# A change to a kernel

A Trainium2 kernel in raw Bass. Each change is traced through the code before it is run; then its result is given, and at the end why.

## The inputs

From the reference program:

~~~python
D_MODEL = 2048
BATCH = 1
SEQ = 512
DEPTH = 1
N_MIXERS = 2
NSA_HEADS = 16
NSA_GROUPS = 4
NSA_HEAD_DIM = 128
NSA_REP = NSA_HEADS // NSA_GROUPS
CMP_LEN = 32
CMP_STRIDE = 16
SEL_BLOCK = 64
N_SELECT = 16
WINDOW = 512
Q_BLOCK = 128
NSA_IN = NSA_HEADS * NSA_HEAD_DIM + 6 * NSA_GROUPS * NSA_HEAD_DIM + 3 * NSA_HEADS
ML_HEADS = 8
ML_V_DIM = D_MODEL // ML_HEADS
ML_QK_DIM = ML_V_DIM // 2
ML_CHUNK = 64
ML_IN = 2 * ML_HEADS * ML_QK_DIM + 2 * ML_HEADS * ML_V_DIM + 2 * ML_HEADS
D_FF = -(-8 * D_MODEL // (3 * 256)) * 256
EPS = 1e-6
NEG_INIT = -1e30
kernel_name = 'hybrid_nsa_mlstm_swiglu_trunk'
_drawn_inputs = setup_inputs
def setup_inputs(seed: int = 0) -> dict:
    key = jax.random.key(seed)
    ks = jax.random.split(key, 24)
    n_nsa = sum(1 for i in range(DEPTH) if i % N_MIXERS == 0)
    n_ml = sum(1 for i in range(DEPTH) if i % N_MIXERS == 1)
    dh = NSA_HEAD_DIM
    f32 = jnp.float32
    def nrm(k, shape, scale):
        return jax.random.normal(k, shape, f32) * scale
    f_bias = jnp.linspace(3.0, 6.0, ML_HEADS, dtype=f32)
    b_if = jnp.concatenate([nrm(ks[14], (n_ml, ML_HEADS), 0.1),
                            f_bias[None, :] + nrm(ks[15], (n_ml, ML_HEADS), 0.1)], axis=-1)
    return {
        'x': nrm(ks[0], (BATCH, SEQ, D_MODEL), 1.0),
        'norm_mix_g': 1.0 + nrm(ks[1], (DEPTH, D_MODEL), 0.02),
        'norm_ffn_g': 1.0 + nrm(ks[2], (DEPTH, D_MODEL), 0.02),
        'nsa_w_in': nrm(ks[3], (n_nsa, D_MODEL, NSA_IN), D_MODEL ** -0.5),
        'nsa_b_gate': nrm(ks[4], (n_nsa, 3 * NSA_HEADS), 0.1),
        'nsa_q_norm_g': 1.0 + nrm(ks[5], (n_nsa, dh), 0.02),
        'nsa_k_norm_g': 1.0 + nrm(ks[6], (n_nsa, 3, dh), 0.02),
        'nsa_cmp_pos': nrm(ks[7], (n_nsa, 2, CMP_LEN, dh), 0.1),
        'nsa_cmp_w1': nrm(ks[8], (n_nsa, 2, CMP_LEN * dh, dh), (CMP_LEN * dh) ** -0.5),
        'nsa_cmp_b1': nrm(ks[9], (n_nsa, 2, dh), 0.02),
        'nsa_cmp_w2': nrm(ks[10], (n_nsa, 2, dh, dh), dh ** -0.5),
        'nsa_w_out': nrm(ks[11], (n_nsa, NSA_HEADS * dh, D_MODEL), (NSA_HEADS * dh) ** -0.5),
        'ml_w_in': nrm(ks[12], (n_ml, D_MODEL, ML_IN), D_MODEL ** -0.5),
        'ml_b_if': b_if,
        'ml_out_norm_g': 1.0 + nrm(ks[13], (n_ml, ML_HEADS * ML_V_DIM), 0.02),
        'ml_w_out': nrm(ks[16], (n_ml, ML_HEADS * ML_V_DIM, D_MODEL), (ML_HEADS * ML_V_DIM) ** -0.5),
        'ffn_w_gate': nrm(ks[17], (DEPTH, D_MODEL, D_FF), D_MODEL ** -0.5),
        'ffn_w_up': nrm(ks[18], (DEPTH, D_MODEL, D_FF), D_MODEL ** -0.5),
        'ffn_w_down': nrm(ks[19], (DEPTH, D_FF, D_MODEL), D_FF ** -0.5),
    }
def setup_inputs(seed=0):
    import zlib
    import numpy as np
    out = dict(_drawn_inputs(seed))
    spreads = {}
    factors = {'norm_mix_g': 8.0,
     'norm_ffn_g': 3.832,
     'nsa_b_gate': 7.011,
     'nsa_q_norm_g': 8.0,
     'nsa_k_norm_g': 8.0,
     'nsa_cmp_b1': 8.0}
    for name, (base, spread) in spreads.items():
        noise = np.random.default_rng([zlib.crc32(name.encode()), seed]).standard_normal(out[name].shape)
        drawn = base * np.exp(spread * noise) if base else spread * noise
        out[name] = __import__('jax').numpy.asarray(drawn.astype(out[name].dtype))
    for name, factor in factors.items():
        out[name] = (out[name] * factor).astype(out[name].dtype)
    return out
~~~

## The kernel

This version passes the check below. Parts that the changes do not touch are left out, as marked.

~~~python
import concourse.bass as bass
from concourse import mybir
from contextlib import ExitStack
P = 128
S, D = 512, 2048
HEADS, GROUPS, DH = 16, 4, 128
REP = HEADS // GROUPS
CMP_LEN, CMP_STRIDE = 32, 16
N_CMP = (S - CMP_LEN) // CMP_STRIDE + 1
CPAD = 32
SEL_BLOCK, N_SELECT, WINDOW = 64, 16, 512
D_FF = 5632
EPS = 1e-6
MASKED = -2.0 ** 100
FLOOR = -2.0 ** 66
TT = S // P
KD = D // P
# ... lines 18 to 22 left out
RAW, RING = 2, 4
CMP_UNITS = 12
T0 = 2 * CMP_UNITS
P0, P_UNITS = T0 + 2, 16
A0 = P0 + GROUPS * P_UNITS
B0 = A0 + 24
F0, F_UNITS = B0 + 8, 24
# ... lines 30 to 43 stand in the diff
    ACT, ALU, AX = mybir.ActivationFunctionType, mybir.AluOpType, mybir.AxisListType
    NC4 = N_CMP * GROUPS
    ctx = ExitStack()
    with ctx:
        def sb(name, shape, dt=f32):
            return ctx.enter_context(nc.sbuf_tensor(name, shape, dt))
        def over(name, shape, at, dt=f32):
            return nc.alloc_sbuf_tensor_at(name, shape, dt, offset=at)
        def sem(name):
            return ctx.enter_context(nc.semaphore(name))
        hTh, hTl = sb("hTh", [P, KD, S], f32r), sb("hTl", [P, KD, S], f32r)
# ... lines 55 to 57 left out
        ot = x_rows[:, :, :].rearrange("p t d -> p (t d)").rearrange("p (h s) -> p h s", s=S)
        x2 = x_rows
        q_at = nc.sbuf_base
        qh, ql = sb("qh", [P, REP, S], f32r), sb("ql", [P, REP, S], f32r)
        kh, kl = sb("kh", [P, 2, S], f32r), sb("kl", [P, 2, S], f32r)
        vh, vl = sb("vh", [P, TT, 2 * DH], f32r), sb("vl", [P, TT, 2 * DH], f32r)
# ... lines 64 to 66 left out
        h_rows = over("h_rows", [P, 2, TT, 512], q_at)
        mTh, mTl = over("mTh", [P, 4, S], q_at + 16 * 1024, f32r), over("mTl", [P, 4, S], q_at + 24 * 1024, f32r)
        stage_at = nc.sbuf_base
        kst, vst = sb("kst", [P, 2, S]), sb("vst", [P, 2, S])
# ... lines 71 to 77 stand in the diff
        ident, ident16 = sb("ident", [P, P]), sb("ident16", [P, P], bf16)
        inv128 = sb("inv128", [P, P])
# ... lines 80 to 96 stand in the diff
        rqs, rqn = sb("rqs", [P, REP * TT]), sb("rqn", [P, REP * TT])
        krr = sb("krr", [P, 8])
        ss, rr = sb("ss", [P, 16]), sb("rr", [P, 4])
        cmx, csum = sb("cmx", [P, REP * TT]), sb("csum", [P, REP * TT])
        nmax, nb, sums, wgt = (sb(n, [P, 2]) for n in ("nmax", "nb", "sums", "wgt"))
        ps = ctx.enter_context(nc.psum_tensor("ps", [P, 8, S], f32))
        def bank(b):
            return ps[:, b, :]
# ... lines 105 to 107 left out
        x2_loaded = sem("x2_loaded")
        raw_loaded = [sem(f"raw_loaded{i}") for i in range(RAW)]
        hi_ready, lo_ready, units_used = sem("hi_ready"), sem("lo_ready"), sem("units_used")
# ... lines 111 to 121 left out
        vst_ready, ksq_ready, kst_ready, ksum_done = sem("vst_ready"), sem("ksq_ready"), sem("kst_ready"), sem("ksum_done")
        k_den, k_root, kdiag_ready, kb_done, k_norm = (sem(n) for n in ("k_den", "k_root", "kdiag_ready", "kb_done", "k_norm"))
        q_hi, q_lo, qsq_ready, qsum_done = sem("q_hi"), sem("q_lo"), sem("qsq_ready"), sem("qsum_done")
        q_den, rqn_ready, k_hi, k_lo, v_hi, v_lo = (sem(n) for n in ("q_den", "rqn_ready", "k_hi", "k_lo", "v_hi", "v_lo"))
        group_ready, cs_done, cs_ready, c_exp, pc_ready = (sem(n) for n in ("group_ready", "cs_done", "cs_ready", "c_exp", "pc_ready"))
        trc_done, ptc_ready = sem("trc_done"), sem("ptc_ready")
        s_done, nb_ready, exp_done, p_ready = sem("s_done"), sem("nb_ready"), sem("exp_done"), sem("p_ready")
        tr_done, pt_hi, pt_lo, pv_done, o_ready = (sem(n) for n in ("tr_done", "pt_hi", "pt_lo", "pv_done", "o_ready"))
        ot_hi, ot_lo, own_hi, own_lo = sem("ot_hi"), sem("ot_lo"), sem("own_hi"), sem("own_lo")
        x2a_added, x2b_added, x2_sq = sem("x2a_added"), sem("x2b_added"), sem("x2_sq")
# ... lines 132 to 138 left out
        w_up_v = w_up[0].rearrange("(q k p) c -> q p k c", k=4, p=P)
        w1_v = cmp_w1[0].rearrange("t (j l p) c -> t j p l c", l=8, p=P)
        w_out_v = w_out[0].rearrange("(q k p) c -> q p k c", k=4, p=P)
# ... lines 142 to 149 stand in the diff
            def done(self, ins):
                ins.then_inc(vector_done, 1)
                self.local += 1
            def settle(self):
                wait(self.eng, vector_done, self.base + self.local, self.per, self.i)
            def enter(self, i, per):
                self.base += self.local
                self.local, self.per, self.i = 0, per, i
            def leave(self, turns):
# ... lines 159 to 164 stand in the diff
            def unit(n, halves, per=0, i=0):
                if n >= RAW:
                    wait(sp, lo_ready, n - RAW + 1, per, i)
                for dst, src in halves:
                    sp.dma_start(dst, src).then_inc(raw_loaded[n % RAW], 16)
            def k_halves(n, src, k):
                dst = raw[:, n % RAW, :].rearrange("p (k c) -> p k c", k=k)
                return [(dst[:, a:a + k // 2, :], src[:, a:a + k // 2, :]) for a in (0, k // 2)]
            def column_halves(n, src_a, src_b):
                dst = raw[:, n % RAW, :].rearrange("p (k c) -> p k c", k=4)
# ... lines 175 to 229 left out
        def _(pool):
            pool.dma_start(rows[0:64, :], cmp_pos[0].rearrange("t l d -> (t l) d")).then_inc(rows_loaded, 16)
            pool.dma_start(rows[64:66, :], cmp_b1[0]).then_inc(rows_loaded, 16)
            pool.dma_start(rows[66:67, :], q_g).then_inc(rows_loaded, 16)
            pool.dma_start(rows[67:70, :], k_g[0]).then_inc(rows_loaded, 16)
            pool.memset(ident[:, :], 0.0).then_inc(zeroed, 1)
            pool.memset(causal[:, :], 0.0).then_inc(zeroed, 1)
            pool.memset(causal_cmp[:, :, :], 0.0).then_inc(zeroed, 1)
            pool.memset(inv128[:, :], 1.0 / P).then_inc(zeroed, 1)
            pool.memset(neg_half[:, :], -0.5).then_inc(zeroed, 1)
            pool.memset(kch[:, :, :].bitcast(f32), 0.0).then_inc(zeroed, 1)
            pool.memset(kcl[:, :, :].bitcast(f32), 0.0).then_inc(zeroed, 1)
# ... lines 242 to 247 left out
            pool.affine_select(out=causal_cmp[:, :, :], in_=causal_cmp[:, :, :], compare_op=ALU.is_ge,
                               fill=MASKED, base=-(CMP_LEN - 1), pattern=[[P, TT], [-CMP_STRIDE, CPAD]],
                               channel_multiplier=1).then_inc(consts_ready, 1)
            pool.dma_start(bgate[:, :], b_gate.to_broadcast([P, NG])).then_inc(bgate_loaded, 16)
            pool.dma_start(w2[:, :, :], cmp_w2[0].rearrange("t p d -> p t d")).then_inc(w2_loaded, 16)
            def inverse_root(ap, done):
                n, m = ap.shape
                pool.tensor_tensor(ap, ap, neg_half[0:n, 0:1].to_broadcast([n, m]), ALU.pow).then_inc(done, 1)
            for t in range(TT):
                pool.wait_ge(rms_den, t + 1)
                inverse_root(rr[:, t:t + 1], rms_root)
            pool.wait_ge(kc_den, 1)
            inverse_root(krr[0:NC4, 0:1], kc_root)
# ... lines 261 to 268 stand in the diff
            pool.wait_ge(ot_lo, OWN // 2)
            pool.dma_start(x2[:, :, :], x[0].rearrange("(t p) d -> p t d", p=P)).then_inc(x2_loaded, 16)
            pool.dma_start(gain_row[:, :], ffn_g.to_broadcast([P, D])).then_inc(gain2_loaded, 16)
# ... lines 272 to 274 left out
        def _(act):
            def copy(dst, src):
                return nc.scalar.activation(dst, src, ACT.Copy)
            def square(dst, src):
                return nc.scalar.activation(dst, src, ACT.Square)
            def split(n, per=0, i=0):
                wait(act, raw_loaded[n % RAW], 32 * (n // RAW + 1), 32 * per // RAW, i)
                if n >= RING:
                    wait(act, units_used, n - RING + 1, per, i)
                copy(wh[:, n % RING, :], raw[:, n % RAW, :]).then_inc(hi_ready, 1)
# ... lines 285 to 327 left out
            def values_out(per, i, p):
                wait(act, units_used, P0 + 4, per, i)
                for b in range(2):
                    copy(vst[:, b, :], bank(6 + b)).then_inc(vst_ready, 1)
            def keys_out(per, i, p):
                wait(act, units_used, P0 + 8, per, i)
                for b in range(2):
                    square(sq[:, b, :], bank(6 + b)).then_inc(ksq_ready, 1)
            def queries_out(per, i, p, h0):
                wait(act, units_used, P0 + 12 + 2 * h0, per, i)
                if h0 == 0:
                    wait(act, kb_done, 2, 2, p)
                else:
                    wait(act, qsum_done, 1, 2, p)
                for h in (h0, h0 + 1):
                    copy(qh[:, h, :], bank(6 + h - h0)).then_inc(q_hi, 1)
                    square(sq[:, h - h0, :], bank(6 + h - h0)).then_inc(qsq_ready, 1)
            def keys_split(p):
                wait(act, k_norm, 2, 2, p)
                copy(kh[:, :, :], kst[:, :, :]).then_inc(k_hi, 1)
            def values_split(p):
                wait(act, vst_ready, 2, 2, p)
                copy(vh[:, :, :].rearrange("p t c -> p (t c)"), vst[:, :, :].rearrange("p a s -> p (a s)"))\
                    .then_inc(v_hi, 1)
            for u in range(P_UNITS):
# ... lines 353 to 356 left out
                if u == 11:
                    queries_out(0, 0, 0, 0)
                if u == 15:
                    queries_out(0, 0, 0, 2)
                split(P0 + u + RING)
# ... lines 362 to 408 stand in the diff
                        if j == K_AT:
# ... lines 410 to 425 stand in the diff
                    copy(hTh[:, 4 * c + kk, :], bank(kk + 4 * (c == 3))).then_inc(h2T_hi, 1)
            for c in range(4):
                split(B0 + 2 * c + RING)
                split(B0 + 2 * c + 1 + RING)
# ... lines 430 to 438 left out
            def slab(s, last):
                for j in range(F_UNITS):
# ... lines 441 to 445 left out
                    if j in (7, 15):
                        for c in range(2):
                            wait(act, m_ready, (j - 7) // 4 + c + 1, 4, s)
                            copy(mTh[:, (j - 7) // 4 + c, :], ffn_work[:, 2 + c, :]).then_inc(m_hi, 1)
# ... lines 450 to 455 left out
        def _(dve):
            own = Own(dve)
            def lo(dst, src, hi, done):
                nc.vector.tensor_tensor(dst, src, hi.bitcast(f32), ALU.subtract).then_inc(done, 1)
            def split(n, per=0, i=0):
                wait(dve, hi_ready, n + 1, per, i)
                lo(wl[:, n % RING, :], raw[:, n % RAW, :], wh[:, n % RING, :], lo_ready)
# ... lines 463 to 560 left out
            def keys_norm(p, b):
                wait(dve, kst_ready, 2, 2, p)
                wait(dve, kb_done, b + 1, 2, p)
                nc.vector.tensor_tensor(kst[:, b, :], kst[:, b, :], bank(0), ALU.mult).then_inc(k_norm, 1)
            def queries_out(p, h0):
                for h in (h0, h0 + 1):
                    wait(dve, qsq_ready, h + 1, 4, p)
                    lo(ql[:, h, :], bank(6 + h - h0), qh[:, h, :], q_lo)
            def queries_den(p, h0):
                wait(dve, qsum_done, h0 // 2 + 1, 2, p)
                at = slice(h0 * TT, (h0 + 2) * TT)
                nc.vector.tensor_scalar(rqn[:, at], bank(0)[:, at], EPS, float(DH), ALU.add, ALU.mult)\
                    .then_inc(q_den, 1)
# ... lines 574 to 576 left out
            def values_split(p):
                wait(dve, v_hi, 1, 1, p)
                lo(vl[:, :, :].rearrange("p t c -> p (t c)"), vst[:, :, :].rearrange("p a s -> p (a s)"),
                   vh[:, :, :].rearrange("p t c -> p (t c)"), v_lo)
            for u in range(P_UNITS):
# ... lines 582 to 592 left out
                if u == 13:
                    queries_den(0, 0)
                if u == 15:
                    queries_out(0, 2)
# ... lines 597 to 632 stand in the diff
                    wait(dve, c_exp, 1, 1, g)
                    own.done(nc.vector.reduce_sum(csum[:, :], pc[:, :, :], axis=AX.X))
                    own.settle()
                    own.done(nc.vector.tensor_scalar_max(csum[:, :], csum[:, :], 1e-30))
# ... lines 637 to 640 left out
                    own.done(nc.vector.tensor_tensor(csum[:, :].rearrange("p (h t) -> p h t", h=REP),
                                                     csum[:, :].rearrange("p (h t) -> p h t", h=REP),
                                                     gate3[:, :, :, 0], ALU.mult))
# ... lines 644 to 657 stand in the diff
                    own.settle()
# ... lines 659 to 672 stand in the diff
                    if i <= STEPS:
                        weigh(i - 1)
                    if i == 1:
                        compressed_weigh()
                    if i % 8 == 1 and i < STEPS:
                        wait(dve, trc_done, i // 8 + 1, REP, g)
# ... lines 679 to 704 stand in the diff
                        keys_den(g + 1)
                    if j == KSUM_AT:
                        keys_diag(g + 1)
                    if j == KB_AT - 1:
                        keys_norm(g + 1, 0)
                    if j == KB2_AT - 1:
                        keys_norm(g + 1, 1)
                    if j == Q_AT:
# ... lines 713 to 730 stand in the diff
                    dve.wait_ge(units_used, B0 + u + 1)
                    for b in range(2):
                        at = x2[:, 2 * b:2 * b + 2, u * 256:(u + 1) * 256]
                        nc.vector.tensor_tensor(at, at, bank(4 + 2 * half + b).rearrange("p (t c) -> p t c", t=2),
                                                ALU.add).then_inc(x2b_added, 1)
# ... lines 736 to 741 left out
                nc.vector.tensor_tensor(h_rows[:, c % 2, :, :], x2[:, :, c * 512:(c + 1) * 512],
                                        gain_row[:, c * 512:(c + 1) * 512].rearrange("p (a d) -> p a d", a=1)
                                        .to_broadcast([P, TT, 512]), ALU.mult).then_inc(h2_ready, 1)
# ... lines 745 to 755 left out
            nc.vector.tensor_scalar(rr[:, :], rr[:, :], P ** -2.0, None, ALU.mult).then_inc(r2_den, 1)
# ... lines 757 to 799 left out
        def _(pe):
            def mm(out_, a, b, start=False, stop=False):
                return nc.tensor.matmul(out_, a, b, start=start, stop=stop, skip_group_check=True)
            def mm3(out_, a, b, start, stop):
                mm(out_, a[0], b[0], start=start)
                mm(out_, a[0], b[1])
                return mm(out_, a[1], b[0], stop=stop)
# ... lines 807 to 843 left out
            for ty in range(2):
                for j in range(CMP_UNITS):
# ... lines 846 to 850 left out
                    else:
# ... lines 852 to 856 left out
                        for ll in range(8):
                            l = 8 * (j - 8) + ll
                            o, e = l % CMP_STRIDE, l // CMP_STRIDE
                            at = slice(ll * P, (ll + 1) * P)
# ... lines 861 to 864 left out
                        last.then_inc(units_used, 1)
# ... lines 866 to 870 left out
                    if n == CMP_UNITS + 2:
                        pe.wait_ge(kc_sq, 1)
                        mm(bank(7)[0:NC4, 0:1], sq[:, 0, 0:NC4], inv128[:, 0:1], True, True).then_inc(kcsum_done, 1)
                    if n == CMP_UNITS + 6:
                        pe.wait_ge(kc_diag, 1)
                        mm(bank(7)[:, 0:NC4], inv128[0:NC4, :], sq[0:NC4, 0, 0:NC4], True, True).then_inc(kcb_done, 1)
            for q in range(2):
                n = T0 + q
                arrive(n)
                for kk in range(8):
                    k, at = 8 * q + kk, slice(kk * P, (kk + 1) * P)
                    last = mm3(bank(5), (wh[:, n % RING, at], wl[:, n % RING, at]), (hTh[:, k, :], hTl[:, k, :]),
                               k == 0, k == KD - 1)
                last.then_inc(units_used, 1)
            pe.wait_ge(gelu_done, 2)
            pe.wait_ge(kc_raw, 1)
            for grp in range(GROUPS):
                last = mm(bank(6)[0:N_CMP, grp * DH:(grp + 1) * DH], hdn[:, 1, :, grp], w2[:, 1, :], True, True)
            last.then_inc(vc_done, 1)
            def proj_half(u, half, per, i, p):
# ... lines 891 to 902 stand in the diff
                    columns_half(n, u % 4, half, 6 + half)
            def keys_sums(p):
                wait(pe, ksq_ready, 2, 2, p)
# ... lines 906 to 915 left out
            def queries_sums(p, h0):
                wait(pe, qsq_ready, h0 + 2, 4, p)
                if h0:
                    wait(pe, q_den, 1, 2, p)
                for h in (h0, h0 + 1):
                    for t in range(TT):
                        last = mm(bank(0)[:, h * TT + t:h * TT + t + 1], sq[:, h - h0, t * P:(t + 1) * P],
                                  inv128[:, 0:1], True, True)
                last.then_inc(qsum_done, 1)
            for u in range(P_UNITS):
# ... lines 926 to 938 left out
                    keys_bcast(0, 0)
                if u == 10:
                    keys_bcast(0, 1)
# ... lines 942 to 983 stand in the diff
                    c, q = u // 3, u % 3
                    if half == 0:
                        arrive(A0 + u)
                        if c == 0:
                            pe.wait_ge(ot_lo, 2 * q + 2)
                    if q == 0 and c:
# ... lines 990 to 999 stand in the diff
                        h = i // 8
                        wait(pe, pc_ready, 1, 1, g)
                        if h:
                            wait(pe, ptc_ready, h, REP, g)
# ... lines 1004 to 1011 left out
                    wait(pe, p_ready, i + 1, STEPS, g)
                    if i >= 2:
                        wait(pe, pt_lo, i - 1, STEPS, g)
                    for k in range(t + 1):
                        ks = slice(k * P, (k + 1) * P)
                        last = nc.tensor.transpose(bank(4 + i % 2)[:, ks], pbuf[:, i % 2, ks], ident[:, :])
# ... lines 1018 to 1046 stand in the diff
                    pe.wait_ge(h2T_lo, 4 * c)
                if c == 3:
                    pe.wait_ge(x2b_added, 16)
                for kk in range(4):
# ... lines 1051 to 1054 left out
            pe.wait_ge(own_lo, REP)
            pe.wait_ge(x2a_added, 16)
            for c in range(8):
# ... lines 1058 to 1060 left out
                for half in range(2):
                    bk = 4 + 2 * (c % 2) + half
                    for tt in range(2):
                        for kk in range(4):
                            k, at = OWN + kk, slice(kk * 256, (kk + 1) * 256)
                            ts = slice((2 * half + tt) * P, (2 * half + tt + 1) * P)
# ... lines 1067 to 1069 left out
                last.then_inc(units_used, 1)
# ... lines 1071 to 1081 left out
            def slab(s):
                for j in range(F_UNITS):
# ... lines 1084 to 1103 left out
                    for t in range(TT):
                        for kk in range(2):
                            k, at, ts = 2 * q + kk, slice(kk * 512, (kk + 1) * 512), slice(t * P, (t + 1) * P)
                            last = mm3(bank(4 * (c % 2) + t), (mTh[:, k, ts], mTl[:, k, ts]),
                                       (wh[:, n % RING, at], wl[:, n % RING, at]), k == 0, k == 3)
                    last.then_inc(units_used, 1)
# ... lines 1110 to 1116 stand in the diff
def kernel(**inputs):
    import numpy as _np
    import concourse.bacc as _bacc
# ... lines 1120 to 1134 left out
~~~

## The check

Each version is built for the chip and then run in the instruction-level simulator with its race detector on. The run must end, and the outputs must be finite and agree with the reference within bounds. A version can fail by a data race, a semaphore race, a deadlock, NaN or inf, wrong values, a read of memory that it has not written, or a refusal by the build. The simulator fills memory that was never written with NaN and refuses most reads of bytes that still belong to an earlier tile.

## Change 1, to the kernel above

~~~diff
--- before.py
+++ after.py
@@ -30,14 +30,22 @@
 SLABS = D_FF // 512
 LAST = GROUPS - 1
 OWN = LAST * REP
-STEPS = REP * TT * 2
-FILL_P = [[0, 1, 2], [3, 4], [5], [6], [7], []] + [[u] for u in range(8, 16)] + [[]] \
-    + [[u] for u in range(16, 24)] + [[]] + [[24, 25], [26, 27], [28], [29], [30], [31], [], []]
-FILL_A = [[] if i % 4 == 3 else [2 * (3 * (i // 4) + i % 4), 2 * (3 * (i // 4) + i % 4) + 1] for i in range(STEPS)]
-V_AT, K_AT, Q_AT, Q2_AT = (FILL_P.index(next(f for f in FILL_P if u in f)) for u in (7, 15, 23, 31))
-KSUM_AT, KB_AT, KB2_AT, QSUM_AT, QSUM2_AT = 15, 18, 20, 26, 31
+STEPS = REP * 2 * TT
+HEAD_FILL = [0, 1, 2, 3]
+FILL_P = [[4], [5], [6], [7], [8], [], [9], [10], [11], [], [12], [13], [14], [15], [], [16], [17], [],
+          [18], [19], [20], [21], [22], [23], [], [24], [25], [26], [27], [28], [29], [30]]
+TAIL_P = [31]
+FILL_A = [[], [], [], []] * 8
+TAIL_A = [47]
+_next = 4
+for _i in range(STEPS):
+    _n = 0 if _i % TT == 1 else 1 if _i in (7, 15, 23, 27, 31) else 2
+    FILL_A[_i] = list(range(_next, _next + _n))
+    _next += _n
+V_AT, K_AT, Q_AT = (next(i for i, f in enumerate(FILL_P) if u in f) for u in (7, 15, 23))
+KSUM_AT, KB_AT, KB2_AT, QSUM_AT, KSPLIT_AT = K_AT + 2, K_AT + 5, K_AT + 7, Q_AT + 3, STEPS - 2
 assert S // SEL_BLOCK <= N_SELECT and WINDOW >= S
-assert len(FILL_P) == len(FILL_A) == STEPS
+assert _next == TAIL_A[0] and len(FILL_P) == STEPS
 def nsa_swiglu_block(nc, x, mix_g, ffn_g, w_in, b_gate, q_g, k_g, cmp_pos, cmp_w1, cmp_b1, cmp_w2,
                      w_out, w_gate, w_up, w_down, out):
     f32, f32r, bf16 = mybir.dt.float32, mybir.dt.float32r, mybir.dt.bfloat16
@@ -71,7 +79,12 @@
         gain_row = over("gain_row", [P, D], stage_at)
         ffn_work = over("ffn_work", [P, 4, S], stage_at)
         pbuf = sb("pbuf", [P, 2, S])
-        pth, ptl = sb("pth", [P, 2, S], f32r), sb("ptl", [P, 2, S], f32r)
+        PT_AT = [0, 3, 6, 4]
+        pt_at = nc.sbuf_base
+        pth, ptl = sb("pth", [P, 10, P], f32r), sb("ptl", [P, 10, P], f32r)
+        w2 = over("w2", [P, 2, DH], pt_at)
+        hdn = over("hdn", [P, 2, N_CMP, GROUPS], pt_at + 1024)
+        rows = over("rows", [P, P], pt_at + 2048)
         sq = sb("sq", [P, 2, S])
         diag = sq[:, :, :].rearrange("p a s -> p (a s)").rearrange("p (j c) -> p j c", c=P)
         rbc = over("rbc", [P, S], nc.sbuf_base - 4 * S)
@@ -80,17 +93,14 @@
         neg_half = sb("neg_half", [P, 1])
         causal = sb("causal", [P, P], bf16)
         causal_cmp = sb("causal_cmp", [P, TT, CPAD], bf16)
-        rows = sb("rows", [P, P])
         cols = sb("cols", [P, 72])
         gains = sb("gains", [P, 3])
         bgate = sb("bgate", [P, NG])
         gates = sb("gates", [P, TT, NG])
         gates_g = sb("gates_g", [P, TT, 3 * REP])
-        w2 = sb("w2", [P, 2, DH])
         hb = sb("hb", [P, 2])
-        hdn = sb("hdn", [P, 2, N_CMP, GROUPS])
         kch, kcl = sb("kch", [P, GROUPS, CPAD], f32r), sb("kcl", [P, GROUPS, CPAD], f32r)
-        kcgh, kcgl = sb("kcgh", [P, CPAD], f32r), sb("kcgl", [P, CPAD], f32r)
+        kcg = sb("kcg", [P, 2, CPAD], f32r)
         vc, vcg = sb("vc", [CPAD, GROUPS, DH]), sb("vcg", [CPAD, DH])
         pc = sb("pc", [P, REP * TT, CPAD])
         ptc = sb("ptc", [CPAD, S])
@@ -142,8 +152,8 @@
         w_down_v = w_down[0].rearrange("(q k p) c -> p q k c", k=2, p=P)
         def wait(eng, s, base, per=0, i=0):
             eng.wait_ge(s, i * per + base if per else base)
-        def ended(fill, i):
-            return [u // 2 for u in fill[i] if u % 2]
+        def ended(halves):
+            return [u // 2 for u in halves if u % 2]
         class Own:
             def __init__(self, eng):
                 self.eng, self.base, self.local, self.per, self.i = eng, 0, 0, 0, 0
@@ -159,6 +169,12 @@
                 assert self.local == self.per, (self.local, self.per)
                 self.base += turns * self.per
                 self.local, self.per, self.i = 0, 0, 0
+        def pt_tiles(i, pt):
+            t, bk = i % TT, bank(4 + i % 2)
+            if t < TT - 1:
+                return [(pt[:, t:t + 3 * t + 1:3, :], bk[:, 0:(t + 1) * P].rearrange("p (k c) -> p k c", c=P))]
+            return [(pt[:, t:t + 7:3, :], bk[:, 0:t * P].rearrange("p (k c) -> p k c", c=P)),
+                    (pt[:, PT_AT[t] + t, :], bk[:, t * P:(t + 1) * P])]
         block = ctx.enter_context(nc.Block())
         @block.sync
         def _(sp):
@@ -261,8 +277,9 @@
             def group_roots(p):
                 wait(pool, k_den, 1, 1, p)
                 inverse_root(krr[:, :], k_root)
-                wait(pool, q_den, 2, 2, p)
-                inverse_root(rqn[:, :], rqn_ready)
+                for b in range(2):
+                    wait(pool, q_den, b + 1, 2, p)
+                    inverse_root(rqn[:, b * 2 * TT:(b + 1) * 2 * TT], rqn_ready)
             group_roots(0)
             with pool.Fori(0, LAST) as g:
                 group_roots(g + 1)
@@ -362,47 +379,57 @@
                 if u == 12:
                     keys_split(0)
             values_split(0)
-            def attention(g, fill, last):
+            def attention(g, fill, tail, last):
                 def compressed_exp():
                     wait(act, cs_ready, 1, 1, g)
                     nc.scalar.activation(pc[:, :, :], pc[:, :, :], ACT.Exp).then_inc(c_exp, 1)
                 def probs(i):
-                    nk = (i // 2 % TT + 1) * P
+                    t, m = i % TT, i // (2 * TT) * TT + i % TT
+                    nk = (t + 1) * P
                     wait(act, nb_ready, i + 1, STEPS, g)
                     nc.scalar.activation(pbuf[:, i % 2, 0:nk], bank(2 + i % 2)[:, 0:nk], ACT.Exp,
-                                         bias=nb[:, i % 2:i % 2 + 1], scale=rqs[:, i // 2:i // 2 + 1],
+                                         bias=nb[:, i % 2:i % 2 + 1], scale=rqs[:, m:m + 1],
                                          accum_out=sums[:, i % 2:i % 2 + 1]).then_inc(exp_done, 1)
                 def pt_part(i):
-                    nk = (i // 2 % TT + 1) * P
                     wait(act, tr_done, i + 1, STEPS, g)
-                    if i >= 2:
-                        wait(act, pv_done, i - 1, STEPS, g)
-                    copy(pth[:, i % 2, 0:nk], bank(4 + i % 2)[:, 0:nk]).then_inc(pt_hi, 1)
+                    if i >= TT and i % TT == 0:
+                        wait(act, pv_done, i // TT, 2 * REP, g)
+                    for dst, src in pt_tiles(i, pth):
+                        last = copy(dst, src)
+                    last.then_inc(pt_hi, 1)
                 def head_out(h):
-                    wait(act, pv_done, 2 * TT * (h + 1), STEPS, g)
+                    wait(act, pv_done, 2 * (h + 1), 2 * REP, g)
                     if last:
                         copy(hTh[:, OWN + h, :], bank(1)).then_inc(own_hi, 1)
                     else:
                         copy(ot[:, bass.ds(g * REP + h, 1), :].rearrange("p a b -> p (a b)"), bank(1))\
                             .then_inc(o_ready, 1)
-                if last:
-                    act.wait_ge(o_ready, OWN)
-                    for q in range(OWN // 2):
-                        copy(hTh[:, 2 * q:2 * q + 2, :], ot[:, 2 * q:2 * q + 2, :]).then_inc(ot_hi, 1)
-                probs(0)
-                compressed_exp()
-                for i in range(1, STEPS + 1):
-                    if i < STEPS:
-                        probs(i)
-                    pt_part(i - 1)
-                    if i > 8 and i % 8 == 1:
-                        head_out(i // 8 - 1)
-                    j = i - 1
-                    for u in ended(fill, j):
+                def first_out(q):
+                    copy(hTh[:, 2 * q:2 * q + 2, :], ot[:, 2 * q:2 * q + 2, :]).then_inc(ot_hi, 1)
+                def splits(units):
+                    for u in units:
                         if last:
                             split(A0 + u + RING)
                         else:
                             split(P0 + P_UNITS + u + RING, P_UNITS, g)
+                if last:
+                    act.wait_ge(o_ready, OWN)
+                    first_out(0)
+                    first_out(1)
+                probs(0)
+                compressed_exp()
+                if last:
+                    for q in range(2, OWN // 2):
+                        first_out(q)
+                splits(ended(HEAD_FILL))
+                for i in range(1, STEPS + 1):
+                    if i < STEPS:
+                        probs(i)
+                    j = i - 1
+                    pt_part(j)
+                    if j >= 8 and j % 8 == 0:
+                        head_out(j // 8 - 1)
+                    splits(ended(fill[j]))
                     if not last:
                         if j == V_AT:
                             values_out(P_UNITS, g + 1, g + 1)
@@ -410,16 +437,18 @@
                             keys_out(P_UNITS, g + 1, g + 1)
                         if j == Q_AT:
                             queries_out(P_UNITS, g + 1, g + 1, 0)
-                        if j == Q2_AT:
+                        if j == KSPLIT_AT:
                             wait(act, s_done, STEPS, STEPS, g)
-                            queries_out(P_UNITS, g + 1, g + 1, 2)
                             keys_split(g + 1)
+                if not last:
+                    queries_out(P_UNITS, g + 1, g + 1, 2)
                 head_out(REP - 1)
+                splits(ended(tail))
                 if not last:
                     values_split(g + 1)
             with act.Fori(0, LAST) as g:
-                attention(g, FILL_P, False)
-            attention(LAST, FILL_A, True)
+                attention(g, FILL_P, TAIL_P, False)
+            attention(LAST, FILL_A, TAIL_A, True)
             def hidden_part(c):
                 for kk in range(4):
                     act.wait_ge(h2T_banks, 4 * c + kk + 1)
@@ -597,36 +626,59 @@
                 split(P0 + u + RING)
                 if u == 12:
                     keys_split(0)
-            queries_den(0, 2)
-            values_split(0)
             dve.wait_ge(vc_ready, 1)
             dve.wait_ge(kc_lo, 1)
             dve.wait_ge(gates_ready, 1)
-            def attention(g, fill, last):
-                wait(dve, rqn_ready, 1, 1, g)
-                own.done(nc.vector.tensor_copy(rqs[:, :], rqn[:, :]))
-                own.done(nc.vector.tensor_copy(kcgh[:, :], kch[:, bass.ds(g, 1), :].bitcast(f32)
+            def attention(g, fill, tail, last):
+                own.done(nc.vector.tensor_copy(kcg[:, 0, :], kch[:, bass.ds(g, 1), :].bitcast(f32)
                                                .rearrange("p a c -> p (a c)")))
-                own.done(nc.vector.tensor_copy(kcgl[:, :], kcl[:, bass.ds(g, 1), :].bitcast(f32)
+                own.done(nc.vector.tensor_copy(kcg[:, 1, :], kcl[:, bass.ds(g, 1), :].bitcast(f32)
                                                .rearrange("p a c -> p (a c)")))
                 own.done(nc.vector.tensor_copy(gates_g[:, :, :], gates[:, :, bass.ds(g * (3 * REP), 3 * REP)]))
                 nc.vector.tensor_copy(vcg[:, :], vc[:, bass.ds(g, 1), :].rearrange("p a d -> p (a d)"))\
                     .then_inc(group_ready, 1)
+                queries_den(g, 2)
+                values_split(g)
+                def first_out(q):
+                    dve.wait_ge(ot_hi, q + 1)
+                    lo(hTl[:, 2 * q:2 * q + 2, :], ot[:, 2 * q:2 * q + 2, :], hTh[:, 2 * q:2 * q + 2, :], ot_lo)
+                def splits(units):
+                    for u in units:
+                        if last and u % 3 == 2:
+                            if u == 2:
+                                dve.wait_ge(x2_loaded, 16)
+                            dve.wait_ge(units_used, A0 + u + 1)
+                            for b in range(2):
+                                at = x2[:, 2 * b:2 * b + 2, u // 3 * 256:(u // 3 + 1) * 256]
+                                nc.vector.tensor_tensor(at, at, bank(6 + b).rearrange("p (t c) -> p t c", t=2),
+                                                        ALU.add).then_inc(x2a_added, 1)
+                        if last:
+                            split(A0 + u + RING)
+                        else:
+                            split(P0 + P_UNITS + u + RING, P_UNITS, g)
+                if last:
+                    first_out(0)
+                    first_out(1)
+                wait(dve, rqn_ready, 2, 2, g)
+                own.done(nc.vector.tensor_copy(rqs[:, :], rqn[:, :]))
                 own.settle()
-                if last:
-                    for q in range(OWN // 2):
-                        dve.wait_ge(ot_hi, q + 1)
-                        lo(hTl[:, 2 * q:2 * q + 2, :], ot[:, 2 * q:2 * q + 2, :], hTh[:, 2 * q:2 * q + 2, :], ot_lo)
                 def each(ap):
                     return ap.rearrange("p (i a) -> p i a", a=1).to_broadcast([P, REP * TT, CPAD])
                 def compressed_scores():
-                    sc = bank(0).rearrange("p (i c) -> p i c", c=CPAD)
+                    sc = ps[:, 0:2, :].rearrange("p b (i n c) -> p (b i) n c", n=2, c=CPAD)
                     wait(dve, cs_done, 1, 1, g)
-                    own.done(nc.vector.reduce_max(cmx[:, :], sc, axis=AX.X))
+                    for h in range(REP):
+                        at = slice(h * TT, (h + 1) * TT)
+                        last_ = nc.vector.tensor_tensor(pc[:, at, :], sc[:, at, 1, :], causal_cmp[:, :, :], ALU.add)
+                    own.done(last_)
+                    own.settle()
+                    own.done(nc.vector.tensor_tensor(pc[:, :, :], pc[:, :, :], sc[:, :, 0, :], ALU.add))
+                    own.settle()
+                    own.done(nc.vector.reduce_max(cmx[:, :], pc[:, :, :], axis=AX.X))
                     own.settle()
                     own.done(nc.vector.tensor_scalar_max(cmx[:, :], cmx[:, :], FLOOR))
                     own.settle()
-                    own.done(nc.vector.tensor_tensor(pc[:, :, :], sc, each(cmx[:, :]), ALU.subtract))
+                    own.done(nc.vector.tensor_tensor(pc[:, :, :], pc[:, :, :], each(cmx[:, :]), ALU.subtract))
                     own.settle()
                     nc.vector.tensor_tensor(pc[:, :, :], pc[:, :, :], each(rqs[:, :]), ALU.mult).then_inc(cs_ready, 1)
                 def compressed_weigh():
@@ -644,14 +696,14 @@
                     own.settle()
                     nc.vector.tensor_tensor(pc[:, :, :], pc[:, :, :], each(csum[:, :]), ALU.mult).then_inc(pc_ready, 1)
                 def maximum(i):
-                    nk = (i // 2 % TT + 1) * P
-                    e, m = slice(i % 2, i % 2 + 1), i // 2
+                    nk = (i % TT + 1) * P
+                    e, m = slice(i % 2, i % 2 + 1), i // (2 * TT) * TT + i % TT
                     wait(dve, s_done, i + 1, STEPS, g)
                     own.done(nc.vector.tensor_reduce(nmax[:, e], bank(2 + i % 2)[:, 0:nk], AX.X, ALU.max, negate=True))
                     own.settle()
                     nc.vector.tensor_scalar(nb[:, e], nmax[:, e], rqs[:, m:m + 1], None, ALU.mult).then_inc(nb_ready, 1)
                 def weigh(i):
-                    h, t, b = i // 8, i // 2 % TT, i % 2
+                    h, b, t = i // (2 * TT), i // TT % 2, i % TT
                     nk, e = (t + 1) * P, slice(i % 2, i % 2 + 1)
                     wait(dve, exp_done, i + 1, STEPS, g)
                     own.done(nc.vector.tensor_scalar_max(wgt[:, e], sums[:, e], 1e-30))
@@ -659,14 +711,19 @@
                     own.done(nc.vector.reciprocal(wgt[:, e], wgt[:, e]))
                     own.settle()
                     gate = gates_g[:, t, 3 * h + 1 + b:3 * h + 2 + b]
-                    nc.vector.tensor_scalar(pbuf[:, b, 0:nk], pbuf[:, b, 0:nk], wgt[:, e], gate, ALU.mult, ALU.mult)\
+                    nc.vector.tensor_scalar(pbuf[:, i % 2, 0:nk], pbuf[:, i % 2, 0:nk], wgt[:, e], gate, ALU.mult, ALU.mult)\
                         .then_inc(p_ready, 1)
                 def pt_part(i):
-                    nk = (i // 2 % TT + 1) * P
                     wait(dve, pt_hi, i + 1, STEPS, g)
-                    lo(ptl[:, i % 2, 0:nk], bank(4 + i % 2)[:, 0:nk], pth[:, i % 2, 0:nk], pt_lo)
+                    for (dst, src), (hi, _) in zip(pt_tiles(i, ptl), pt_tiles(i, pth)):
+                        last_ = nc.vector.tensor_tensor(dst, src, hi.bitcast(f32), ALU.subtract)
+                    last_.then_inc(pt_lo, 1)
                 maximum(0)
                 compressed_scores()
+                if last:
+                    for q in range(2, OWN // 2):
+                        first_out(q)
+                splits(ended(HEAD_FILL))
                 for i in range(1, STEPS + 2):
                     if i < STEPS:
                         maximum(i)
@@ -679,26 +736,14 @@
                         nc.vector.tensor_copy(ptc[:, :], bank(0)[0:CPAD, :]).then_inc(ptc_ready, 1)
                     if i < 2:
                         continue
-                    pt_part(i - 2)
                     j = i - 2
+                    pt_part(j)
+                    if last and j >= 8 and j % 8 == 0:
+                        dve.wait_ge(own_hi, j // 8)
+                        lo(hTl[:, OWN + j // 8 - 1, :], bank(1), hTh[:, OWN + j // 8 - 1, :], own_lo)
+                    splits(ended(fill[j]))
                     if last:
-                        if j >= 8 and j % 8 == 0 or j == STEPS - 1:
-                            h = (j + 7) // 8 - 1
-                            dve.wait_ge(own_hi, h + 1)
-                            lo(hTl[:, OWN + h, :], bank(1), hTh[:, OWN + h, :], own_lo)
-                        for u in ended(fill, j):
-                            if u % 3 == 2:
-                                if u == 2:
-                                    dve.wait_ge(x2_loaded, 16)
-                                dve.wait_ge(units_used, A0 + u + 1)
-                                for b in range(2):
-                                    at = x2[:, 2 * b:2 * b + 2, u // 3 * 256:(u // 3 + 1) * 256]
-                                    nc.vector.tensor_tensor(at, at, bank(6 + b).rearrange("p (t c) -> p t c", t=2),
-                                                            ALU.add).then_inc(x2a_added, 1)
-                            split(A0 + u + RING)
                         continue
-                    for u in ended(fill, j):
-                        split(P0 + P_UNITS + u + RING, P_UNITS, g)
                     if j == K_AT:
                         keys_out(g + 1)
                     if j == KSUM_AT - 1:
@@ -713,18 +758,19 @@
                         queries_out(g + 1, 0)
                     if j == QSUM_AT - 1:
                         queries_den(g + 1, 0)
-                    if j == Q2_AT:
-                        queries_out(g + 1, 2)
-                    if j == Q2_AT + 1:
+                    if j == KSPLIT_AT:
                         keys_split(g + 1)
-                    if j == STEPS - 1:
-                        queries_den(g + 1, 2)
-                        values_split(g + 1)
+                if last:
+                    dve.wait_ge(own_hi, REP)
+                    lo(hTl[:, OWN + REP - 1, :], bank(1), hTh[:, OWN + REP - 1, :], own_lo)
+                else:
+                    queries_out(g + 1, 2)
+                splits(ended(tail))
             with dve.Fori(0, LAST) as g:
                 own.enter(g, DVE_GROUP)
-                attention(g, FILL_P, False)
+                attention(g, FILL_P, TAIL_P, False)
                 own.leave(LAST)
-            attention(LAST, FILL_A, True)
+            attention(LAST, FILL_A, TAIL_A, True)
             for c in range(4):
                 for half in range(2):
                     u = 2 * c + half
@@ -891,12 +937,12 @@
                 n = P0 + u
                 if half == 0:
                     arrive(n, per, i)
-                    if u == 4:
-                        wait(pe, vst_ready, 2, 2, p)
-                    if u == 8:
-                        wait(pe, kst_ready, 2, 2, p)
-                    if u == 12:
-                        wait(pe, q_lo, 2, 4, p)
+                if u == 4:
+                    wait(pe, vst_ready, half + 1, 2, p)
+                if u == 8:
+                    wait(pe, kst_ready, half + 1, 2, p)
+                if u == 12:
+                    wait(pe, q_lo, half + 1, 4, p)
                 if u < 4:
                     tokens_half(n, u % 4, half, 6 + half)
                 else:
@@ -942,42 +988,47 @@
                 if u == 12:
                     wait(pe, k_norm, 2)
                     queries_sums(0, 0)
-            queries_sums(0, 2)
-            def attention(g, fill, last_group):
-                wait(pe, q_lo, 4, 4, g)
-                wait(pe, group_ready, 1, 1, g)
-                for i in range(REP * TT):
-                    h, t = i // TT, i % TT
-                    ts, at = slice(t * P, (t + 1) * P), bank(0)[:, i * CPAD:(i + 1) * CPAD]
-                    mm3(at, (qh[:, h, ts], ql[:, h, ts]), (kcgh[:, :], kcgl[:, :]), True, False)
-                    last = mm(at, ident16[:, :], causal_cmp[:, t, :], stop=True)
-                last.then_inc(cs_done, 1)
+            def attention(g, fill, tail, last_group):
+                def compressed_scores():
+                    wait(pe, group_ready, 1, 1, g)
+                    wait(pe, q_den, 2, 2, g)
+                    wait(pe, v_hi, 1, 1, g)
+                    for i in range(REP * TT):
+                        h, t = i // TT, i % TT
+                        ts, at = slice(t * P, (t + 1) * P), i % 8 * 2 * CPAD
+                        mm(bank(i // 8)[:, at:at + 2 * CPAD], qh[:, h, ts], kcg[:, :, :].rearrange("p n c -> p (n c)"),
+                           start=True)
+                        last = mm(bank(i // 8)[:, at:at + CPAD], ql[:, h, ts], kcg[:, 0, :], stop=True)
+                    last.then_inc(cs_done, 1)
                 def scores(i):
-                    h, t, b = i // 8, i // 2 % TT, i % 2
+                    h, b, t = i // (2 * TT), i // TT % 2, i % TT
                     ts, nk, bk = slice(t * P, (t + 1) * P), (t + 1) * P, bank(2 + i % 2)
                     if i >= 2:
                         wait(pe, exp_done, i - 1, STEPS, g)
                     mm3(bk[:, 0:nk], (qh[:, h, ts], ql[:, h, ts]), (kh[:, b, 0:nk], kl[:, b, 0:nk]), True, False)
                     mm(bk[:, t * P:nk], ident16[:, :], causal[:, :], stop=True).then_inc(s_done, 1)
-                def values(i):
-                    h, t, b = i // 8, i // 2 % TT, i % 2
-                    if i == 0:
+                def values(m):
+                    h, b = m // 2, m % 2
+                    if m == 0:
                         wait(pe, v_lo, 1, 1, g)
-                    if i % 8 == 0:
+                    if b == 0:
                         wait(pe, ptc_ready, h + 1, REP, g)
                         if h and last_group:
                             pe.wait_ge(own_lo, h)
                         elif h:
                             wait(pe, o_ready, h, REP, g)
                         mm(bank(1), vcg[:, :], ptc[:, :], start=True)
-                    wait(pe, pt_lo, i + 1, STEPS, g)
-                    for k in range(t + 1):
-                        ks, vs = slice(k * P, (k + 1) * P), slice(b * DH, (b + 1) * DH)
-                        last = mm3(bank(1)[:, t * P:(t + 1) * P], (vh[:, k, vs], vl[:, k, vs]),
-                                   (pth[:, i % 2, ks], ptl[:, i % 2, ks]), False, b == 1 and k == t)
+                    wait(pe, pt_lo, TT * (m + 1), STEPS, g)
+                    for k in range(TT):
+                        vs, at = slice(b * DH, (b + 1) * DH), slice(PT_AT[k] + k, PT_AT[k] + TT)
+                        last = mm3(bank(1)[:, k * P:], (vh[:, k, vs], vl[:, k, vs]),
+                                   (pth[:, at, :].rearrange("p t c -> p (t c)"), ptl[:, at, :].rearrange("p t c -> p (t c)")),
+                                   False, b == 1 and k == TT - 1)
                     last.then_inc(pv_done, 1)
                 def filler(w):
                     u, half = w // 2, w % 2
+                    if u == 0:
+                        wait(pe, q_lo, 3 + half, 4, g)
                     if not last_group:
                         proj_half(u, half, P_UNITS, g + 1, g + 1)
                         return
@@ -990,10 +1041,21 @@
                         pe.wait_ge(x2a_added, 2 * (c - 1) + half + 1)
                     tokens_half(A0 + u, q, half, 6 + half, 12)
                 wait(pe, k_lo, 1, 1, g)
+                wait(pe, q_lo, 2, 4, g)
                 scores(0)
                 scores(1)
+                if not last_group:
+                    filler(HEAD_FILL[0])
+                queries_sums(g, 2)
+                if not last_group:
+                    filler(HEAD_FILL[1])
+                compressed_scores()
+                for w in HEAD_FILL[0 if last_group else 2:]:
+                    filler(w)
                 for i in range(STEPS):
-                    t, nk = i // 2 % TT, (i // 2 % TT + 1) * P
+                    t = i % TT
+                    if i > TT and t == 1:
+                        values(i // TT - 1)
                     for w in fill[i]:
                         filler(w)
                     if i % 8 == 0:
@@ -1018,29 +1080,25 @@
                     last.then_inc(tr_done, 1)
                     if i + 2 < STEPS:
                         scores(i + 2)
-                    if i:
-                        values(i - 1)
                     if last_group:
                         continue
                     if i == KSUM_AT:
-                        wait(pe, ptc_ready, 2, REP, g)
+                        wait(pe, ptc_ready, KSUM_AT // 8 + 1, REP, g)
                         keys_sums(g + 1)
                     if i == KB_AT:
-                        wait(pe, ptc_ready, 3, REP, g)
+                        wait(pe, ptc_ready, KB_AT // 8 + 1, REP, g)
                         keys_bcast(g + 1, 0)
                     if i == KB2_AT:
                         keys_bcast(g + 1, 1)
                     if i == QSUM_AT:
-                        wait(pe, ptc_ready, 4, REP, g)
+                        wait(pe, ptc_ready, QSUM_AT // 8 + 1, REP, g)
                         queries_sums(g + 1, 0)
-                    if i == QSUM2_AT:
-                        queries_sums(g + 1, 2)
-                values(STEPS - 1)
-                if not last_group:
-                    wait(pe, o_ready, REP, REP, g)
+                for w in tail:
+                    filler(w)
+                values(2 * REP - 1)
             with pe.Fori(0, LAST) as g:
-                attention(g, FILL_P, False)
-            attention(LAST, FILL_A, True)
+                attention(g, FILL_P, TAIL_P, False)
+            attention(LAST, FILL_A, TAIL_A, True)
             def hidden_tiles(c):
                 pe.wait_ge(h2_ready, c + 1)
                 if 0 < c < 3:
@@ -1110,7 +1168,7 @@
             with pe.Fori(0, SLABS - 1) as s:
                 slab(s)
             slab(SLABS - 1)
-DVE_GROUP = 4 + 3 + 4 + 3 * STEPS
+DVE_GROUP = 4 + 5 + 4 + 3 * STEPS
 _INS = ['x', 'norm_mix_g', 'norm_ffn_g', 'nsa_w_in', 'nsa_b_gate', 'nsa_q_norm_g', 'nsa_k_norm_g', 'nsa_cmp_pos',
         'nsa_cmp_w1', 'nsa_cmp_b1', 'nsa_cmp_w2', 'nsa_w_out', 'ffn_w_gate', 'ffn_w_up', 'ffn_w_down']
 _OUTS = [((1, 512, 2048), 'float32')]
~~~

### Trace

1. Hunks in order.
 - Constants: step order becomes (h, b, t). FILL lists now hold half-units, with HEAD_FILL 0..3 and tails 31 and 47. FILL_A is generated by a loop.
 - `pth`/`ptl` become ten 128-column slots; `w2`, `hdn` and `rows` are laid over `pth`; `kcgh`/`kcgl` become `kcg`.
 - `ended` takes a list; `pt_tiles` is new.
 - Pool: `rqn` is rooted in two halves, so `rqn_ready` rises by 2 per group.
 - ACT: `pt_part` waits `pv_done` once per four steps; there are new `first_out`, `splits` and tail calls.
 - DVE: `queries_den(g, 2)` and `values_split(g)` move into `attention`; the compressed mask is added on DVE from banks 0 and 1; the x2 adds move into `splits`.
 - PE: half-wise waits on banks 6/7; compressed scores use banks 0 and 1; `values(m)` runs once per (h, b); fillers run at the head, in the loop and in the tail; the closing `o_ready` wait is gone.
 - `DVE_GROUP` changes by 2.

2. Slots of `pt_tiles`. t=0 gives {0}; t=1 gives 1:5:3, {1,4}; t=2 gives 2:9:3, {2,5,8}; t=3 gives 3:10:3, {3,6,9}, plus PT_AT[3]+3 = 7. `values` reads k=0: 0..3, k=1: 4..6, k=2: 8..9, k=3: 7. Each (k, t) maps to PT_AT[k]+t in both places, so the layouts agree.

3. Reuse of the slots. `pt_part(4)` on ACT waits `pv_done` 1, from `values(0)` at PE i=5. That waits `pt_lo` 4, from DVE i=5, which needs `pt_hi` 4 from ACT i=4. No cycle. `ptl` follows through `pt_hi`.

4. Overlays. `w2` takes 0..1023, `hdn` 1024..2015 and `rows` 2048..2559, all inside the 5120 bytes of `pth`. Does the first `pth` write wait for PE's reads of `w2` and `hdn`? ACT's `pt_part(0)` waits `tr_done` 1, and the Trainium skill's TensorE page says matmuls complete in program order. The `w2`/`hdn` matmuls are earlier in that queue. The reader of `rows` is in left-out lines. Space: +2048 for pth/ptl, −2528 for the three tiles.

5. Compressed scores. Each i takes 64 columns; 8 fit a bank, and i//8 gives bank 0 or 1. `start=True` clears the bank's bits but leaves data, and the next matmul follows directly on set bits, so the ql·kch term adds. DVE takes one PSUM input per `tensor_tensor`. `causal_cmp` comes from Pool: DVE's `rqn_ready` wait follows Pool's own later work, so the write is ordered.

6. Bank 1 without the closing `o_ready` wait. Could `compressed_scores` of g+1 overwrite bank 1 during `head_out(3)`? `wait(pe, v_hi, 1, 1, g)` needs ACT's `values_split`, queued after `head_out(REP - 1)`. Ordered.

7. `vcg` overwrite at the next group's head: its last reader is `values(6)` at PE i=29. DVE passed `queries_out(g+1, 2)`, which needs `qsq_ready`, which needs `units_used` for P0+16, raised by tail half 31 after `values(6)`. Ordered.

8. DVE own count: 3 copies plus `rqs` is 4; compressed scores have 5 `own.done` calls; the weigh part is partly left out and keeps 4; 3 per step. This matches `DVE_GROUP`.

9. FILL_P marks: V_AT=3, K_AT=13, Q_AT=23, so KSUM 15, KB 18, KB2 20, QSUM 26: the same sum and broadcast steps as before. Half 16 (u=8) sits at i=15 and waits `kst_ready` 1, from DVE j=13, i.e. DVE i=15, whose `maximum(15)` needs `scores(15)` from PE i=13. It proceeds. Half 24 at i=25 waits `q_lo` 1 from DVE i=25; `scores(25)` comes from PE i=23. It proceeds too.

10. FILL_A by hand, from _next=4: i0 [4,5]; i1 []; i2 [6,7]; i3 [8,9]; i4 [10,11]; i5 []; i6 [12,13]; i7 [14]; i8 [15,16]; i9 []; i10 [17,18]; i11 [19,20]; i12 [21,22]; i13 []; i14 [23,24]; i15 [25]; and so on to i31 [46]. The assertion `_next == TAIL_A[0]` holds at 47.

11. Do the fillers of the last group always find their banks released? `if q == 0 and c:` leads to `pe.wait_ge(x2a_added, 2 * (c - 1) + half + 1)`. The increment is on DVE, two per unit with `u % 3 == 2`, inside `splits(ended(fill[j]))` with j = i − 2.
 - Half 6 (u=3, c=1) at i=2 needs x2a 1, from u=2, whose half 5 ended at j=0, so DVE i=2. `maximum(2)` there needs `scores(2)` from PE i=0. Passes.
 - Half 12 (u=6, c=2) at i=6 needs 3, from u=5, ended at j=4, DVE i=6. `scores(6)` is from PE i=4, and `pt_part(4)` needs `values(0)` at PE i=5. Passes.
 - Half 18 is u=9, c=3, q=0, half 0, so it needs x2a 5. Units 2 and 5 give only 4; the fifth comes from u=8, whose last half is 17. Halves 17 and 18 are in the same list, fill[10].

12. Following i=10. PE runs half 17, raises `units_used`, then meets `filler(18)` and waits x2a_added ≥ 5. The add for u=8 belongs to `ended(fill[10])`, executed by DVE at j=10, loop i=12. That iteration begins with `maximum(12)`, which does `wait(dve, s_done, i + 1, STEPS, g)`, i.e. the 13th score of the group. `scores(12)` is issued by PE as `scores(i + 2)` at the end of i=10, behind the blocked filler. PE waits on DVE and DVE on PE.

13. Is there any other source for the fifth increment? The only printed `.then_inc(x2a_added, 1)` is that one in `splits`; the head call covers units 0 and 1, which add nothing. The old lists never paired such halves: three units filled three steps and the fourth was empty, so the next q=0 unit came two steps after the add's unit. Could another engine free DVE? `s_done` comes only from `scores` on PE. The cycle does not depend on timing. Half 24 at i=14, beside half 23, has the same shape and would be the next.

14. Weighing. Nothing before the last group was seen to fail in the printed lines, though some waits (keys sums, `rows`) are left out. The cycle in `attention(LAST, ...)` at PE i=10 is certain on every schedule, so the run is expected to stop there with PE waiting on `x2a_added` and DVE on `s_done`. The forecast is a deadlock.

Verdict before the run: it deadlocks (chance of passing: 4 in 100).

### Result

The version deadlocked.

~~~text
DeadlockException: Deadlock detected!
simulate(): machine quiescent with 54 timeline(s) still parked — deadlock:
  core 0 I-1575: parked on SemWait { wait: SyncWait { sync_type: semaphore, id: 182, ant_name: Some("tr_done"), wait_mode: sem_ge_imm, wait_value: Some(107), wait_reg: None }, receive_overhead_ns: 8 }
  core 0 I-3414: parked on SemWait { wait: SyncWait { sync_type: semaphore, id: 178, ant_name: Some("s_done"), wait_mode: sem_ge_imm, wait_value: Some(109), wait_reg: None }, receive_overhead_ns: 7 }
  core 0 I-457: parked on SemWait { wait: SyncWait { sync_type: semaphore, id: 113, ant_name: Some("lo_ready"), wait_mode: sem_ge_imm, wait_value: Some(103), wait_reg: None }, receive_overhead_ns: 0 }
[cut]
~~~

## Trying a fix

Step 12 found it. Past 96 earlier steps, `s_done` 109 is DVE's `maximum(12)` and `tr_done` 107 is ACT's `pt_part(10)`; SP's `lo_ready` 103 needs unit 102, split after u=8's adds. PE's own line is cut. Halves 23 and 24 share the slip.

~~~diff
--- before.py
+++ after.py
@@ -40,5 +40,5 @@
 _next = 4
 for _i in range(STEPS):
-    _n = 0 if _i % TT == 1 else 1 if _i in (7, 15, 23, 27, 31) else 2
+    _n = 0 if _i % TT == 1 else 1 if _i in (7, 10, 23, 27, 31) else 2
     FILL_A[_i] = list(range(_next, _next + _n))
     _next += _n
~~~

Step 10 now holds only 17, step 11 starts with 18, step 14 ends with 23 and step 15 holds 24 and 25. PE issues scores 12 and 16 before the waits for 5 and 7. Lists from step 16 on stay the same, so `_next` still ends at 47; pairs 29/30, 35/36 and 41/42 were already apart. The remaining risk is a fault after step 10 of the last group, which the deadlock hid. Chance of passing: 87 in 100.

The patched version passed the check.

The run confirms that parting 17 from 18 and 23 from 24 is enough for the check to pass; the patched version was not run on a chip. The patch cures the fault, and no wait is loosened. Halves 18, 20, 22 and 24 each move to the next step that holds fillers, so step 10 holds one filler instead of two and step 15 two instead of one. No other pair needs mending.

## Why change 1 failed

A wait may not precede, on its engine, an instruction that its increment depends on; an unmet wait holds back what follows it on its engine. The old list was safe because the next q=0 unit came two steps after the unit whose add it needs. One step is enough for the pairs parted here.

A chip would likely hang too (not run); the Trainium skill's hang page lists unsatisfiable waits as a cause.

The trace in hindsight. The forecast was right, and steps 10 to 12 decided it. One remark in step 1 is false but harmless: "FILL lists now hold half-units" is no change, since the old lists held them too, as `[u // 2 for u in fill[i] if u % 2]` shows. The second pair in step 13, "Half 24 at i=14, beside half 23", recounts correctly; the patched version has 24 in step 15. The failing run got through to step 10 of the last group, so the Fori groups, the `rows` overlay and the bank 1 reuse did not stop it earlier; the pass of the patched version settles them for the check only. Step 4 on `rows` and step 8 on the weigh count rested on left-out lines.

To carry over. When filler work is re-packed into the steps of a software pipeline, check for each filler with a wait which consumer iteration raises the semaphore, and that whatever this increment needs from the blocked engine, directly or through another engine, is issued there before the filler.
